# A change to a kernel

A Trainium2 kernel in raw Bass. Each change is traced through the code before it is run; then its result is given, and at the end why.

## The inputs

From the reference program:

~~~python
D_MODEL = 1024
BATCH = 1
SEQ = 512
DEPTH = 2
N_META = 16
ROPE_THETA = 500000.0
EPS = 1e-6
Q_BLOCK = 128
CHUNK = 128
NEG = -1e30
MLA_HEADS = 8
MLA_NOPE = 64
MLA_ROPE = 32
MLA_QK = MLA_NOPE + MLA_ROPE
MLA_V = 64
MLA_Q_RANK = 384
MLA_KV_RANK = 256
SSD_HEADS = 8
SSD_HEAD_DIM = 64
SSD_INNER = SSD_HEADS * SSD_HEAD_DIM
SSD_GROUPS = 2
SSD_STATE = 64
SSD_CONV = 5
SSD_CONV_CH = SSD_INNER + 2 * SSD_GROUPS * SSD_STATE
DIFF_HEADS = 4
DIFF_QK = 64
DIFF_V = 2 * DIFF_QK
DIFF_ROPE = DIFF_QK // 4
MLSTM_HEADS = 4
MLSTM_QK = 64
MLSTM_V = 128
D_MIX = MLA_HEADS * MLA_V + SSD_INNER + DIFF_HEADS * DIFF_V + MLSTM_HEADS * MLSTM_V
D_FF = -(-8 * D_MODEL // (3 * 256)) * 256
IN_COLS = sum(IN_SPLITS)
kernel_name = 'hybrid_mla_ssd_diff_mlstm_encoder'
~~~

The reference program's inputs, by name, type and shape:

~~~text
x: float32 [1, 512, 1024]
meta_tokens: float32 [16, 1024]
attn_norm_g: float32 [2, 1024]
w_in: float32 [2, 1024, 5056]
mla_q_norm_g: float32 [2, 384]
mla_kv_norm_g: float32 [2, 256]
mla_w_uq: float32 [2, 384, 768]
mla_w_ukv: float32 [2, 256, 1024]
mla_q_head_g: float32 [2, 96]
mla_k_head_g: float32 [2, 96]
mla_out_g: float32 [2, 512]
ssd_conv_w: float32 [2, 5, 768]
ssd_conv_b: float32 [2, 768]
ssd_dt_bias: float32 [2, 2, 8]
ssd_a_log: float32 [2, 2, 8]
ssd_d: float32 [2, 8]
ssd_norm_g: float32 [2, 512]
diff_q_head_g: float32 [2, 64]
diff_k_head_g: float32 [2, 64]
diff_lambda: float32 [2, 4, 64]
diff_out_g: float32 [2, 128]
mlstm_i_bias: float32 [2, 2, 4]
mlstm_f_bias: float32 [2, 2, 4]
mlstm_out_g: float32 [2, 128]
w_out: float32 [2, 2048, 1024]
ffn_norm_g: float32 [2, 1024]
w_ffn_in: float32 [2, 1024, 5632]
w_ffn_out: float32 [2, 2816, 1024]
~~~

## The kernel

This version passes the check below. Parts that the changes do not touch are left out, as marked.

~~~python
from contextlib import ExitStack
import numpy as np
import concourse.bass as bass
from concourse import mybir
FP32 = mybir.dt.float32
FP32R = mybir.dt.float32r
ALU = mybir.AluOpType
ACT = mybir.ActivationFunctionType
AX = mybir.AxisListType
DEPTH, D_MODEL, N_META, SEQ = 2, 1024, 16, 512
EPS, NEG = 1e-6, -1e30
P = 128
T = N_META + SEQ
HALF = T // 2
KD = D_MODEL // P
TILES = [(i * P, min(P, T - i * P)) for i in range(-(-T // P))]
NT = len(TILES)
WIDE = NT * P
MLA_H, MLA_NOPE, MLA_ROPE, MLA_V = 8, 64, 32, 64
MLA_QK = MLA_NOPE + MLA_ROPE
MLA_ROWS = MLA_NOPE + 48
Q_RANK, KV_RANK = 384, 256
SSD_H, SSD_P, SSD_G, SSD_N, TAPS = 8, 64, 2, 64, 5
DIFF_H, DIFF_QK, DIFF_V, DIFF_ROPE = 4, 64, 128, 16
ML_H, ML_QK, ML_V = 4, 64, 128
D_FF = 2816
KF = D_FF // P
KM = 16
XS, BM, CM, MISC, ZT, MO, DQ, DK, MQ, MK, MV, CQ, CKV, DV = 0, 4, 5, 6, 7, 11, 15, 19, 23, 25, 27, 31, 34, 36
N_IN = 40
G_SSD, G_ML = 15, 31
SLOT = KD * P
S_OUT1, S_OUT2 = N_IN, N_IN + KD
S_FIN = N_IN + 2 * KD
S_FOUT = S_FIN + 2 * KF
N_SLOT = S_FOUT + 3 * KD
RAW = 2
PARTS = 2
N_RAW = N_SLOT + 1
UQ_HEADS = 3
G_OUT1, G_OUT2, G_FIN, G_FOUT = N_IN, N_IN + KD, N_IN + 2 * KD, N_IN + 2 * KD + 2 * KF
N_GROUP = G_FOUT + KD
CHUNKS_SSD = ((0, 0), (0, 2), (2, 4), (4, 6), (6, 8))
CHUNKS_ML = ((0, 0), (0, 1), (1, 3), (3, 4), (4, 8))
CHUNKS_DIFF = ((0, 2), (2, 4), (4, 6), (6, 7), (7, 8))
LATE_CHUNKS = ((0, 0), (0, 0), (0, 0), (0, 3), (3, 8))
NDEC = 2 * SSD_H + 2 * ML_H
C_ML, C_DT, C_NM = 2 * SSD_H, NDEC, NDEC + 2 * SSD_H
NCOL = C_NM + 2 * ML_H
def layout(fields):
    at, out = 0, {}
    for name, n in fields:
        out[name] = (at, at + n)
        at += n
    return out, at
CONST, N_CONST = layout([("ones", P), ("ident", P), ("mask", 6 * P), ("ones_h", P), ("perm_d", P), ("cos_d", T), ("sin_d", T),
                         ("cos_m", T), ("sin_m", T), ("rowsel", NDEC), ("lin_rs", NCOL), ("lin_i", NCOL), ("lin_sp", NCOL),
                         ("sign", 1)])
PARAM, N_PARAM = layout([("attn_g", KD), ("ffn_g", KD), ("q_g", 3), ("kv_g", 2), ("qh_g", 1), ("kh_g", 1), ("mla_out_g", 4),
# ... lines 60 to 62 left out
STEPS_SSD, STEPS_ML, STEPS = 2 * SSD_H * NT, 2 * ML_H * NT, 2 * (SSD_H + ML_H) * NT
N_ATT_M = MLA_H * NT
N_ATT = N_ATT_M + 2 * DIFF_H * NT
SQ_D, SQ_S, SQ_C, SQ_M = 0, 8, 12, 17
N_SQ = SQ_M + 2 * MLA_H
RS_A, RS_D, RS_S, RS_C, RS_M, RS_F = 0, 1, 9, 10, 12, 12 + 2 * MLA_H
N_RS = RS_F + 1
JOB_UNITS = {4: (SQ_C, 3, RS_C), 6: (SQ_C + 3, 2, RS_C + 1)}
TR_X, TR_MV, TR_OM, TR_DV, TR_OA, TR_OD = range(0, 6 * NT, NT)
class Signal:
    def __init__(self, sem, per):
        self.sem, self.per = sem, per
    def at(self, layer, k):
        return layer * self.per + k
def trunk(nc, x_t, w_stream, w_heads, params, consts, out):
    ctx = ExitStack()
    with ctx:
        def sb(name, shape, dtype=FP32):
            return ctx.enter_context(nc.sbuf_tensor(name, shape, dtype))
        def overlaid(name, shape, dtype, at):
            return nc.alloc_sbuf_tensor_at(name, shape, dtype, offset=at)
        def signal(name, per):
            return Signal(ctx.enter_context(nc.semaphore(name)), per)
# ... lines 86 to 88 left out
        proj_r = overlaid("proj_r", [P, N_IN * T], FP32R, proj_at)
        mix = sb("mix", [P, KM * T], FP32R)
        raw = sb("raw", [P, RAW, SLOT])
        parts_at = nc.sbuf_base
        parts = sb("parts", [P, PARTS, 2, SLOT], FP32R)
        w_head = overlaid("w_head", [P, 4, SLOT], FP32, parts_at)
        o_at = nc.sbuf_base
        o_tok = sb("o_tok", [P, NT, 512])
        o_tok_r = overlaid("o_tok_r", [P, 4 * T], FP32R, o_at)
        v_tok = sb("v_tok", [P, NT * ML_H * (ML_V + 1)])
        sq = sb("sq", [P, 2, T])
        rstd = sb("rstd", [P, T])
        rstd2 = sb("rstd2", [P, T])
        ebuf = sb("ebuf", [P, 2, T])
        mbuf = sb("mbuf", [P, 2, WIDE])
        qh = sb("qh", [P, 2, WIDE])
        kh = sb("kh", [P, 2, T])
        rows = qh[:, 0, 0:T]
        sel_r = sb("sel_r", [P, NDEC], FP32R)
        cols = sb("cols", [P, NT, NCOL])
        enm = sb("enm", [P, NT, 2 * ML_H])
        con = sb("con", [P, N_CONST])
        par = sb("par", [P, DEPTH, N_PARAM])
        sums = sb("sums", [P, 4])
        negmax = sb("negmax", [P, 2])
# ... lines 114 to 125 left out
        pb = ctx.enter_context(nc.psum_tensor("pb", [P, 8, 512], FP32))
        def C(name, rows_=slice(0, P)):
            return con[rows_, CONST[name][0]:CONST[name][1]]
        def par_at(layer, name, i=0, n=1, rows_=slice(0, P)):
            a = PARAM[name][0] + i
            return par[rows_, layer, a:a + n]
        def tile_of(buf, k, a=0, b=T, rows_=slice(0, P)):
            return buf[rows_, k * T + a:k * T + b]
        def halves(ap):
            return ap.rearrange("p (a b) -> p a b", b=HALF)
        def pair(p, rows_=slice(0, P)):
            return pb[rows_, 2 * p:2 * p + 2, 0:HALF]
        def span(p, width, rows_):
            return pair(p, rows_) if width == T else pb[rows_, 2 * p, 0:width]
        def like(ap, width):
            return halves(ap) if width == T else ap
        def token_major(buf, tile0):
            return buf[:, tile0 * T:tile0 * T + NT * 512].rearrange("p (i f) -> p i f", f=512)
        x_tok = v_tok[:, 0:NT * 512].rearrange("p (i f) -> p i f", f=512)
        v_ml = v_tok[:, :].rearrange("p (i h v) -> p i h v", h=ML_H, v=ML_V + 1)
        o_ml = o_dif = o_tok
        v_mla = v_dif = x_tok
        def cb(g, j, a, b, rows_):
            if j == NT - 1:
                return (qh[rows_, 1, a:b], kh[rows_, 1, a:b])[g]
            return tile_of(proj, (MV, DV)[g] + j, a, b, rows_)
        def xg_parts(k):
            return tile_of(mix, k), tile_of(mix, KD + k)
        def ffn_parts(k):
            return tile_of(proj_r, DQ + k), tile_of(proj_r, DQ + KD + k)
        MIXED = [ZT + f for f in range(4)] + [MO + f for f in range(4)] + [CQ + f for f in range(4)] + [DV + f for f in range(4)]
        def mixed_parts(k):
            return tile_of(mix, k), tile_of(proj_r, MIXED[k])
        def head_rows(hd):
            a = 64 * (hd % 2)
            return slice(a, a + 64), slice(64 - a, 128 - a)
        def stacked(hd):
            return range(MQ + 3 * (hd % 2), MQ + 3 * (hd % 2) + 3)
        def stacked_ml(hd):
            return (XS + 3, DV + 2, DV + 3) if hd % 2 else (XS, XS + 1, XS + 2)
        def act_parts(k):
            lead = tile_of(proj_r, k if k < DQ else k + KM)
            rest = tile_of(mix, k) if k < KM else tile_of(proj_r, N_IN - 2 + k - KM) if k < KM + 2 else tile_of(o_tok_r, k - KM - 2)
            return lead, rest
        def rng(d, j):
            return (TILES[j][0], T) if d == 0 else (0, TILES[j][0] + TILES[j][1])
        def runs(lo, hi):
            return [(lo, hi)] if hi <= HALF or lo >= HALF else [(lo, HALF), (HALF, hi)]
        def mask(d, j):
            a = 0 if d == 0 else P + (NT - 1) * P - TILES[j][0]
            lo, hi = rng(d, j)
            c = CONST["mask"][0] + a
            return con[0:TILES[j][1], c:c + hi - lo]
        def unit(u):
            if u < 2 * SSD_H:
                return u // 2, u % 2, (u % 2) * SSD_H + u // 2
            v = u - 2 * SSD_H
            return v // 2, v % 2, 2 * SSD_H + (v % 2) * ML_H + v // 2
        def att(n):
            if n < N_ATT_M:
                hd, i = n // NT, n % NT
                return (qh[0:MLA_ROWS, hd % 2, i * P:(i + 1) * P], kh[0:MLA_ROWS, hd % 2, :],
                        lambda j: v_mla[0:TILES[j][1], j, hd * MLA_V:(hd + 1) * MLA_V], MLA_V, MLA_QK ** -0.5, i, hd)
            hd, i = (n - N_ATT_M) // NT, (n - N_ATT_M) % NT
            r = slice(64 * (hd % 2), 64 * (hd % 2) + 64)
            return (tile_of(proj, DQ + hd // 2, i * P, (i + 1) * P, r), tile_of(proj, DK + hd // 2, rows_=r),
                    lambda j: v_dif[0:TILES[j][1], j, (hd // 2) * DIFF_V:(hd // 2 + 1) * DIFF_V], DIFF_V, DIFF_QK ** -0.5, i, hd)
        def out1_part(n):
            if n < N_ATT_M:
                return (0, n - (N_ATT_M - KD)) if n >= N_ATT_M - KD else None
            return 2 + (n - N_ATT_M) // KD, (n - N_ATT_M) % KD
        def prepare(prep, n, stages=range(5)):
            hd, i = n // NT, n % NT
            stage, ahead = ((3, 1), (4, 1), (0, 2), (1, 2), (2, 2))[i]
            if hd + ahead < MLA_H and stage in stages:
                prep(stage, hd + ahead)
        def opening(value, turned_out, prep):
            order = [value, value, prep, prep, value, value, prep, value, prep, turned_out, turned_out, prep,
                     turned_out, turned_out, prep, prep, turned_out, prep]
            for k, step in enumerate(order):
                c = order[:k].count(step)
                if step == prep:
                    step(c % NT, c // NT)
                else:
                    step(c)
        TURN, TAIL_O = 4, 5
        def bank_pair(g):
            if G_SSD <= g < G_ML:
                return 2
            if G_ML <= g < G_OUT2:
                return 3
            return 1 + g % 3
        def raw_slot(layer, s):
            return (layer * N_RAW + s + (s >= N_IN)) % RAW
        def slot_end(g):
            return g + 1 if g < G_FOUT else S_FOUT + 3 * (g - G_FOUT + 1)
# ... lines 222 to 277 left out
        v_ready = signal("v_ready", NT)
        p_ps = signal("p_ps", 2 * MLA_H)
        p_copy = signal("p_copy", 2 * MLA_H)
        s_ps = signal("s_ps", N_ATT)
        stacks = signal("stacks", ML_H + 2 * DIFF_H)
        max_ready = signal("max_ready", N_ATT)
        p_ready = signal("p_ready", N_ATT)
        t_ps = signal("t_ps", N_ATT)
        tail_ps = signal("tail_ps", N_ATT)
        pt_main = signal("pt_main", N_ATT)
        pt_tail = signal("pt_tail", N_ATT)
        o_ps = signal("o_ps", N_ATT)
        o_evac = signal("o_evac", N_ATT)
        lam_sum = signal("lam_sum", 1)
        lam_exp = signal("lam_exp", 1)
        gsilu = signal("gsilu", KF)
        act_ready = signal("act_ready", KF)
        stored = signal("stored", 0)
        dve_chain = signal("dve_chain", 0)
        pool_chain = signal("pool_chain", 0)
# ... lines 298 to 309 left out
            def released(r):
                l, s = r // N_RAW, r % N_RAW
                return (v_ps.sem, v_ps.at(l, NT)) if s == N_IN else (split.sem, split.at(l, s + 1 if s < N_IN else s))
# ... lines 313 to 327 left out
        def _(pool):
            nc.gpsimd.memset(v_tok[:, :], 0.0).then_inc(cleared.sem, 1)
            nc.gpsimd.memset(mbuf[:, :, :], 0.0).then_inc(cleared.sem, 1)
            nc.gpsimd.memset(qh[:, :, :], 0.0).then_inc(cleared.sem, 1)
            nc.gpsimd.memset(cols[:, :, :], 0.0).then_inc(cleared.sem, 1)
            nc.gpsimd.memset(o_tok[:, :, :], 0.0).then_inc(cleared.sem, 1)
            def rest(l, s):
                n = l * N_SLOT + s
                w = raw[:, raw_slot(l, s), :]
                pool.wait_ge(lead_ready.sem, n + 1)
                nc.gpsimd.tensor_tensor(parts[:, n % PARTS, 1, :], w, parts[:, n % PARTS, 0, :].bitcast(FP32),
                                        ALU.subtract).then_inc(split.sem, 1)
            chained = [0]
            def link(ins):
                chained[0] += 1
                ins.then_inc(pool_chain.sem, 1)
                pool.wait_ge(pool_chain.sem, chained[0])
            def rotate(l, e):
                buf, half = (qh, kh)[e % 2][:, e // 2 % 2, 0:T], MLA_ROPE // 2
                first, second, both = slice(64, 64 + half), slice(96, 96 + half), slice(MLA_NOPE, MLA_ROWS)
                pool.wait_ge(rs_used.sem, rs_used.at(l, 11 + e + 1))
                link(nc.gpsimd.tensor_tensor(rstd[second, :], buf[first, :], C("sin_m", first), ALU.mult))
                link(nc.gpsimd.tensor_tensor(rstd[first, :], buf[second, :], C("sin_m", second), ALU.mult))
                link(nc.gpsimd.tensor_tensor(buf[both, :], buf[both, :], C("cos_m", both), ALU.mult))
                nc.gpsimd.tensor_tensor(buf[both, :], buf[both, :], rstd[both, :], ALU.add).then_inc(roped.sem, 1)
                pool.wait_ge(roped.sem, roped.at(l, 8 + e + 1))
            def stack(l, hd, done, buffers, fixed_tile, moving_tile):
                own, across = head_rows(hd)
                both, lead, other = buffers
                fixed, moving = tile_of(proj, fixed_tile, rows_=own), tile_of(proj, moving_tile, rows_=own)
                link(nc.gpsimd.tensor_scalar(both[own, :], fixed, 1.0, None, ALU.mult))
                link(nc.gpsimd.tensor_tensor(both[across, :], fixed, both[own, :].bitcast(FP32), ALU.subtract))
                link(nc.gpsimd.tensor_scalar(lead[own, :], moving, 1.0, None, ALU.mult))
                link(nc.gpsimd.tensor_scalar(lead[across, :], moving, 1.0, None, ALU.mult))
                nc.gpsimd.tensor_tensor(other[own, :], moving, lead[own, :].bitcast(FP32), ALU.subtract).then_inc(stacks.sem, 1)
                pool.wait_ge(stacks.sem, stacks.at(l, done))
            def stack_dif(l, hd):
                pool.wait_ge(s_ps.sem, s_ps.at(l, N_ATT_M + max(hd - 1, 0) * NT))
                stack(l, hd, ML_H + hd + 1, [tile_of(proj_r, t) for t in stacked(hd)], DQ + hd // 2, DK + hd // 2)
            def stack_ml(l, hd):
                pool.wait_ge(evac.sem, evac.at(l, MK + hd // 2 + 1))
                pool.wait_ge(y_gated.sem, y_gated.at(l, 6 if hd == 0 else SSD_H))
                pool.wait_ge(qk_ps.sem, qk_ps.at(l, max(hd - 1, 0) * 2 * NT))
                stack(l, hd, hd + 1, [tile_of(proj_r, t) for t in stacked_ml(hd)], MK + hd // 2, MQ + hd // 2)
            def mixed_split(l, k):
                lead, other = mixed_parts(k)
                nc.gpsimd.tensor_scalar(lead, tile_of(proj, MIXED[k]), 1.0, None, ALU.mult).then_inc(mixed_lead.sem, 1)
                pool.wait_ge(mixed_lead.sem, mixed_lead.at(l, k + 1))
                nc.gpsimd.tensor_tensor(other, tile_of(proj, MIXED[k]), lead.bitcast(FP32), ALU.subtract).then_inc(mixed.sem, 1)
# ... lines 377 to 428 left out
        def _(pe):
            def product(p, lhs_t, rhs, start, stop, rows_=slice(0, P)):
                for a in range(2):
                    last = nc.tensor.matmul(pb[rows_, 2 * p + a, 0:HALF], lhs_t, rhs[:, a * HALF:(a + 1) * HALF],
                                            start=start, stop=stop)
                return last
            def norm_sum(l, s0, n, p, rows_=slice(0, P), ones="ones"):
                for k in range(n):
                    pe.wait_ge(sq_ready.sem, sq_ready.at(l, s0 + k + 1))
                    product(p, C(ones, rows_), sq[rows_, (s0 + k) % 2, :], k == 0, k == n - 1).then_inc(sq_used.sem, 1)
            def residual_sum(l, count):
                pe.wait_ge(added.sem, added.at(l, count * KD))
                product(0, C("ones"), rstd2, True, True).then_inc(res_sum.sem, 1)
# ... lines 442 to 458 left out
            def dense(l, g, operand):
                pe.wait_ge(evac.sem, evac.at(l, max(g - 2, 0)))
                split_product(l, g, 0, KF if g >= G_FOUT else KD, operand)
            def beside(l, g, j, operand, chunks):
                if chunks[j][0] == 0 and chunks[j][1] > 0:
                    pe.wait_ge(evac.sem, evac.at(l, g))
                split_product(l, g, *chunks[j], operand)
            def row_bcast(l, u, p):
                pe.wait_ge(e_raw.sem, e_raw.at(l, u * NT))
                r = C("rowsel")[:, unit(u)[2]:unit(u)[2] + 1].to_broadcast([P, P])
                if u == 0:
                    product(p, r, rows, True, True).then_inc(rowb.sem, 1)
                else:
                    pe.wait_ge(rows_split.sem, rows_split.at(l, 2))
                    r = sel_r[:, unit(u)[2]:unit(u)[2] + 1].to_broadcast([P, P])
                    product(p, r, tile_of(proj_r, BM), True, False)
                    product(p, r, tile_of(proj_r, CM), False, True).then_inc(rowb.sem, 1)
            def out_transposes(l, idx, src, i):
                b = 4 + idx % 2
                pe.wait_ge(tr_evac.sem, tr_evac.at(l, max(idx - 1, 0)))
                for f in range(4):
                    last = src(b, f, i)
                last.then_inc(tr_ready.sem, 1)
            def to_tokens(tile0):
                def one(b, f, i):
                    a, w = TILES[i]
                    return nc.tensor.transpose(pb[0:w, b, f * P:(f + 1) * P], tile_of(proj, tile0 + f, a, a + w), C("ident"))
                return one
            def to_features(buf):
                def one(b, f, i):
                    w = TILES[i][1]
                    return nc.tensor.transpose(pb[:, b, f * P:f * P + w], buf[0:w, i, f * P:(f + 1) * P],
                                               C("ident")[0:w, 0:w])
                return one
            for l in range(DEPTH):
# ... lines 494 to 608 left out
                w_uv = raw[:, n_uv % RAW, :]
                pe.wait_ge(nd_evac.sem, nd_evac.at(l, 2 * ML_H))
                pe.wait_ge(rs_used.sem, rs_used.at(l, 11))
                def v_product(i):
                    a, wd = TILES[i]
                    pe.wait_ge(v_ready.sem, v_ready.at(l, max(i - 1, 0)))
                    for c in range(2):
                        last = nc.tensor.matmul(pb[0:wd, 4 + i % 2, 0:512], tile_of(proj, CKV + c, a, a + wd),
                                                w_uv[:, c * 512:(c + 1) * 512], start=(c == 0), stop=(c == 1))
                    last.then_inc(v_ps.sem, 1)
                def prep(stage, hd):
                    side = stage // 3
                    e = 2 * hd + side
                    rws = slice(0, MLA_ROWS)
                    if stage in (0, 3):
                        pe.wait_ge(rs_ready.sem, rs_ready.at(l, RS_M + e))
                    if stage == 0:
                        pe.wait_ge(head_in[1 + hd // UQ_HEADS].sem, 16 * (l + 1))
                    if stage in (0, 1):
                        w = w_head[:, 1 + hd // UQ_HEADS, :]
                        o = (hd % UQ_HEADS) * 3 * MLA_ROWS
                        for c in ((0,), (1, 2))[stage]:
                            last = product(3, w[:, o + c * MLA_ROWS:o + (c + 1) * MLA_ROWS], tile_of(proj, CQ + c), c == 0, c == 2, rws)
                        if stage == 1:
                            last.then_inc(p_ps.sem, 1)
                    elif stage == 3:
                        pe.wait_ge(head_in[0].sem, 16 * (l + 1))
                        for c in range(2):
                            o = (2 * hd + c) * MLA_NOPE
                            last = product(3, w_head[:, 0, o:o + MLA_NOPE], tile_of(proj, CKV + c), c == 0, c == 1, slice(0, MLA_NOPE))
                        last.then_inc(p_ps.sem, 1)
                    else:
                        pe.wait_ge(p_copy.sem, p_copy.at(l, e + 1))
                        norm_sum(l, SQ_M + e, 1, 3, rws)
                def scores(n):
# ... lines 644 to 647 left out
                    if n < N_ATT_M:
                        product(n % 2, q, k, True, True).then_inc(s_ps.sem, 1)
                        return
                    pe.wait_ge(stacks.sem, stacks.at(l, ML_H + hd + 1))
                    c, lead, other = stacked(hd)
                    c = c * T + i * P
                    own = head_rows(hd)[0]
                    product(n % 2, proj_r[:, c:c + P], tile_of(proj_r, lead), True, False)
                    product(n % 2, proj_r[own, c:c + P], tile_of(proj_r, other, rows_=own), False, True).then_inc(s_ps.sem, 1)
                def turn(n):
                    pe.wait_ge(p_ready.sem, p_ready.at(l, n + 1))
                    pe.wait_ge(o_evac.sem, o_evac.at(l, max(n - 1, 0)))
                    pe.wait_ge(pt_tail.sem, pt_tail.at(l, n))
                    a, w = TILES[-1]
                    nc.tensor.transpose(pb[0:w, TAIL_O, 0:P], ebuf[:, n % 2, a:a + w], C("ident")).then_inc(tail_ps.sem, 1)
                    pe.wait_ge(pt_main.sem, pt_main.at(l, n))
                    for j, (a, w) in enumerate(TILES[:-1]):
                        last = nc.tensor.transpose(pb[:, TURN, j * P:(j + 1) * P], ebuf[:, n % 2, a:a + w], C("ident"))
                    last.then_inc(t_ps.sem, 1)
                def values(n):
                    _, _, v, dv, _, _, _ = att(n)
                    pe.wait_ge(pt_main.sem, pt_main.at(l, n + 1))
                    pe.wait_ge(pt_tail.sem, pt_tail.at(l, min(n + 2, N_ATT_M if n < N_ATT_M else N_ATT)))
                    pe.wait_ge(o_evac.sem, o_evac.at(l, n))
                    for j, (_, w) in enumerate(TILES):
                        last = nc.tensor.matmul(pb[:, TAIL_O, P:P + dv], mbuf[0:w, n % 2, j * P:(j + 1) * P],
                                                v(j), start=(j == 0), stop=(j == NT - 1))
                    last.then_inc(o_ps.sem, 1)
                def mlstm_turned(i):
                    pe.wait_ge(v_ready.sem, v_ready.at(l, NT))
                    pe.wait_ge(oscaled.sem, oscaled.at(l, i + 1))
                    out_transposes(l, TR_OM + i, to_features(o_ml), i)
                def first_prep(stage, hd):
                    pe.wait_ge(evac.sem, evac.at(l, N_IN))
                    prep(stage, hd)
                opening(v_product, mlstm_turned, first_prep)
# ... lines 684 to 717 left out
                beside(l, G_OUT2 - 1, 0, mixed_parts, ((0, KD),))
                pe.wait_ge(o_evac.sem, o_evac.at(l, N_ATT))
                for i in range(NT):
                    pe.wait_ge(oscaled.sem, oscaled.at(l, 2 * NT + i + 1))
                    out_transposes(l, TR_OD + i, to_features(o_dif), i)
                pe.wait_ge(tr_evac.sem, tr_evac.at(l, TR_OD + NT))
                pe.wait_ge(p_ready.sem, p_ready.at(l, N_ATT))
                pe.wait_ge(evac.sem, evac.at(l, G_OUT2))
                for k in range(KD):
# ... lines 727 to 746 left out
        def _(act):
            chained = [0]
            def link(ins):
                chained[0] += 1
                ins.then_inc(act_chain.sem, 1)
                act.wait_ge(act_chain.sem, chained[0])
            def square(l, s, src, rows_=slice(0, P)):
                act.wait_ge(sq_used.sem, sq_used.at(l, max(s - 1, 0)))
                nc.scalar.activation(halves(sq[rows_, s % 2, :]), src, ACT.Square).then_inc(sq_ready.sem, 1)
            def residual_square(l, s, k):
                n = KD * s + k
                act.wait_ge(added.sem, added.at(l, max(n - 1, 0)))
                nc.scalar.activation(halves(sq[:, k % 2, :]), halves(h[:, k, :]), ACT.Square).then_inc(res_sq.sem, 1)
            def residual_rstd(l, s):
                act.wait_ge(res_sum.sem, res_sum.at(l, s + 1))
                link(nc.scalar.activation(halves(rstd[:, :]), pair(0), ACT.Ln, scale=1.0 / D_MODEL, bias=eps[:, :]))
                nc.scalar.activation(rstd[:, :], rstd[:, :], ACT.Exp, scale=-0.5).then_inc(rs_ready.sem, 1)
            def rsqrt(l, s, p, n, dst, rows_=slice(0, P)):
                act.wait_ge(sq_used.sem, sq_used.at(l, s))
                link(nc.scalar.activation(halves(dst[rows_, :]), pair(p, rows_), ACT.Ln, scale=1.0 / n, bias=eps[rows_, :]))
                nc.scalar.activation(dst[rows_, :], dst[rows_, :], ACT.Exp, scale=-0.5).then_inc(rs_ready.sem, 1)
            def exps(l, n):
                u, j = n // NT, n % NT
                lo, hi = rng(unit(u)[1], j)
                e = ebuf[0:TILES[j][1], n % 2, 0:hi - lo]
                act.wait_ge(e_raw.sem, e_raw.at(l, n + 1))
                nc.scalar.activation(e, e, ACT.Exp).then_inc(e_exp.sem, 1)
            def out_squares(l, base, buf, width_rows=None):
                for i in range(NT):
                    if i >= 2:
                        act.wait_ge(ored.sem, ored.at(l, base + i - 1))
                    nc.scalar.activation(ebuf[:, i % 2, 0:512], buf[:, i, :], ACT.Square).then_inc(osq.sem, 1)
            def out_rstd(l, which, groups):
                act.wait_ge(ored.sem, ored.at(l, (which + 1) * NT))
                link(nc.scalar.activation(hs[:, 0:groups * NT], hs[:, 0:groups * NT], ACT.Ln, scale=groups / 512.0, bias=eps[:, :]))
                nc.scalar.activation(hs[:, 0:groups * NT], hs[:, 0:groups * NT], ACT.Exp, scale=-0.5).then_inc(orstd.sem, 1)
            def softmax(l, n):
                scale = att(n)[4]
                act.wait_ge(max_ready.sem, max_ready.at(l, n + 1))
                act.wait_ge(t_ps.sem, t_ps.at(l, max(n - 1, 0)))
                act.wait_ge(o_evac.sem, o_evac.at(l, max(n - 3, 0)))
                nc.scalar.activation(halves(ebuf[:, n % 2, :]), pair(n % 2), ACT.Exp, scale=scale, bias=negmax[:, n % 2:n % 2 + 1],
                                     accum_out=sums[:, n % 4:n % 4 + 1]).then_inc(p_ready.sem, 1)
            def turned(l, n):
                act.wait_ge(t_ps.sem, t_ps.at(l, n + 1))
                act.wait_ge(o_ps.sem, o_ps.at(l, max(n - 1, 0)))
                nc.scalar.activation(mbuf[:, n % 2, 0:512], pb[:, TURN, 0:512], ACT.Copy).then_inc(pt_main.sem, 1)
            def lead(l, s):
                l, s = l + s // N_SLOT, s % N_SLOT
                if l == DEPTH:
                    return
                n, r = l * N_SLOT + s, l * N_RAW + s + (s >= N_IN)
                act.wait_ge(loaded[r % RAW].sem, 16 * (r // RAW + 1))
                if n >= PARTS:
                    act.wait_ge(w_used.sem, n - PARTS + 1)
                if s == N_IN:
                    act.wait_ge(p_ps.sem, p_ps.at(l, 2 * MLA_H))
                nc.scalar.activation(parts[:, n % PARTS, 0, :], raw[:, r % RAW, :], ACT.Copy).then_inc(lead_ready.sem, 1)
            act.wait_ge(par_in.sem, 16)
            act.wait_ge(eps_ready.sem, 1)
# ... lines 807 to 862 left out
                def tile_square(s, g):
                    act.wait_ge(evac.sem, evac.at(l, g + 1))
                    square(l, SQ_C + s, halves(tile_of(proj, g)))
# ... lines 866 to 886 left out
                def prep(stage, hd):
                    side = stage // 3
                    e = 2 * hd + side
                    if stage in (1, 3):
                        act.wait_ge(p_copy.sem, p_copy.at(l, e + 1))
                        act.wait_ge(sq_used.sem, sq_used.at(l, SQ_M + e - 1))
                        nc.scalar.activation(sq[rws, (SQ_M + e) % 2, :], (qh, kh)[side][rws, hd % 2, 0:T],
                                             ACT.Square).then_inc(sq_ready.sem, 1)
                    elif stage in (2, 4):
                        act.wait_ge(rs_used.sem, rs_used.at(l, 11 + e))
                        rsqrt(l, SQ_M + e + 1, 3, MLA_QK, rstd2, rws)
# ... lines 898 to 945 left out
        def _(dve):
            chained = [0]
            def link(ins):
                chained[0] += 1
                ins.then_inc(dve_chain.sem, 1)
                dve.wait_ge(dve_chain.sem, chained[0])
            def gains(l, k, name, dst):
                lead, rest = dst(k)
                g = par_at(l, name, k)
                link(nc.vector.tensor_scalar(lead, h[:, k, :], g, None, ALU.mult))
                nc.vector.scalar_tensor_tensor(out=rest, in0=h[:, k, :], scalar=g, in1=lead.bitcast(FP32), op0=ALU.mult,
                                               op1=ALU.subtract).then_inc(xg_ready.sem, 1)
            def add_square(l, s, k):
                n = KD * s + k
                dve.wait_ge(res_sq.sem, res_sq.at(l, n + 1))
                if k:
                    dve.wait_ge(added.sem, added.at(l, n))
                    nc.vector.tensor_tensor(rstd2[:, :], rstd2[:, :], sq[:, k % 2, :], ALU.add).then_inc(added.sem, 1)
                else:
                    nc.vector.tensor_copy(rstd2[:, :], sq[:, 0, :]).then_inc(added.sem, 1)
            def mixed_split(l, k):
                lead, rest = mixed_parts(k)
                link(nc.vector.tensor_copy(lead, tile_of(proj, MIXED[k])))
                nc.vector.tensor_tensor(rest, tile_of(proj, MIXED[k]), lead.bitcast(FP32), ALU.subtract).then_inc(mixed.sem, 1)
            def scale_out(l, g, dst):
                dve.wait_ge(w_used.sem, w_used.at(l, slot_end(g)))
                nc.vector.tensor_tensor(halves(dst), pair(bank_pair(g)), halves(rstd[:, :]), ALU.mult).then_inc(evac.sem, 1)
            def residual(l, g, k):
                dve.wait_ge(w_used.sem, w_used.at(l, slot_end(g)))
                nc.vector.tensor_tensor(halves(h[:, k, :]), halves(h[:, k, :]), pair(bank_pair(g)), ALU.add).then_inc(evac.sem, 1)
# ... lines 976 to 991 left out
            def normed(l, src, gain, rows_=slice(0, P), count=True):
                ins = nc.vector.scalar_tensor_tensor(out=src, in0=src, scalar=gain, in1=rstd2[rows_, :], op0=ALU.mult, op1=ALU.mult)
                return ins.then_inc(rs_used.sem, 1) if count else ins
            def from_transposes(l, idx, dst, i, f_major=False, op=None):
                dve.wait_ge(tr_ready.sem, tr_ready.at(l, idx + 1))
                w = TILES[i][1]
                b = 4 + idx % 2
                src = pb[:, b, :].rearrange("p (f t) -> p f t", f=4)[:, :, 0:w] if f_major else pb[0:w, b, 0:512]
                op(dst, src).then_inc(tr_evac.sem, 1)
            def copy(dst, src):
                return nc.vector.tensor_copy(dst, src)
            def feature_block(buf, tile0, i):
                a, w = TILES[i]
                return buf[:, tile0 * T:(tile0 + 4) * T].rearrange("p (f t) -> p f t", t=T)[:, :, a:a + w]
# ... lines 1006 to 1042 left out
            def ssd_head(l, hd):
                own = head_rows(hd)[0]
                dve.wait_ge(m_used.sem, m_used.at(l, (hd + 1) * 2 * NT))
                x = halves(tile_of(proj, XS + hd // 2, rows_=own))
                nc.vector.scalar_tensor_tensor(out=x, in0=x, scalar=par_at(l, "ssd_d", hd, rows_=own), in1=pair(3, own),
                                               op0=ALU.mult, op1=ALU.add).then_inc(y_evac.sem, 1)
            def ssd_gate(l, hd):
                own = head_rows(hd)[0]
                z = tile_of(proj, ZT + hd // 2, rows_=own)
                dve.wait_ge(y_evac.sem, y_evac.at(l, hd + 1))
                nc.vector.tensor_tensor(z, z, tile_of(proj, XS + hd // 2, rows_=own), ALU.mult).then_inc(y_gated.sem, 1)
            def ml_unit(l, v):
                hd, d, _ = unit(2 * SSD_H + v)
# ... lines 1056 to 1071 left out
            def out_sums(l, which, groups):
                for i in range(NT):
                    dve.wait_ge(osq.sem, osq.at(l, which * NT + i + 1))
                    nc.vector.reduce_sum(hs[:, i * groups:(i + 1) * groups],
                                         ebuf[:, i % 2, 0:512].rearrange("p (g v) -> p g v", g=groups), axis=AX.X).then_inc(ored.sem, 1)
            def out_scales(l, which, groups, buf):
                dve.wait_ge(orstd.sem, orstd.at(l, which + 1))
                for i in range(NT):
                    o = buf[:, i, :].rearrange("p (g v) -> p g v", g=groups)
                    if groups == 1:
                        nc.vector.tensor_scalar(buf[:, i, :], buf[:, i, :], hs[:, i:i + 1], None, ALU.mult).then_inc(oscaled.sem, 1)
                    else:
                        nc.vector.tensor_tensor(o, o, hs[:, i * groups:(i + 1) * groups].unsqueeze(2).to_broadcast([P, groups, 512 // groups]),
                                                ALU.mult).then_inc(oscaled.sem, 1)
            def row_max(l, n):
                scale = att(n)[4]
                dve.wait_ge(s_ps.sem, s_ps.at(l, n + 1))
                dve.wait_ge(p_ready.sem, p_ready.at(l, max(n - 1, 0)))
                link(nc.vector.tensor_reduce(rowmax[:, n % 2:n % 2 + 1], pair(n % 2), AX.XY, ALU.max))
                nc.vector.tensor_scalar(negmax[:, n % 2:n % 2 + 1], rowmax[:, n % 2:n % 2 + 1], -scale, None,
                                        ALU.mult).then_inc(max_ready.sem, 1)
            def turned_tail(l, n):
                dve.wait_ge(tail_ps.sem, tail_ps.at(l, n + 1))
                dve.wait_ge(o_ps.sem, o_ps.at(l, max(n - 1, 0)))
                w = TILES[-1][1]
                nc.vector.tensor_copy(mbuf[0:w, n % 2, 512:WIDE], pb[0:w, TAIL_O, 0:P]).then_inc(pt_tail.sem, 1)
            def att_out(l, n):
                _, _, _, dv, _, i, hd = att(n)
                r = rsum[:, n % 2:n % 2 + 1]
                dve.wait_ge(p_ready.sem, p_ready.at(l, n + 1))
                link(nc.vector.reciprocal(r, sums[:, n % 4:n % 4 + 1]))
                src = pb[:, TAIL_O, P:P + dv]
                if n < N_ATT_M:
                    dve.wait_ge(o_ps.sem, o_ps.at(l, n + 1))
                    nc.vector.tensor_scalar(o_tok[:, i, hd * dv:(hd + 1) * dv], src, r, None, ALU.mult).then_inc(o_evac.sem, 1)
                else:
                    o = o_dif[:, i, (hd // 2) * dv:(hd // 2 + 1) * dv]
                    if hd % 2 == 0:
                        dve.wait_ge(o_ps.sem, o_ps.at(l, n + 1))
                        nc.vector.tensor_scalar(o, src, r, None, ALU.mult).then_inc(o_evac.sem, 1)
                    else:
                        link(nc.vector.tensor_tensor(r, r, neg_lam[:, :], ALU.mult))
                        dve.wait_ge(o_evac.sem, o_evac.at(l, n - NT + 1))
                        dve.wait_ge(o_ps.sem, o_ps.at(l, n + 1))
                        nc.vector.scalar_tensor_tensor(out=o, in0=src, scalar=r, in1=o, op0=ALU.mult, op1=ALU.add).then_inc(o_evac.sem, 1)
            nc.vector.memset(eps[:, :], EPS).then_inc(eps_ready.sem, 1)
            dve.wait_ge(par_in.sem, 16)
            for l in range(DEPTH):
# ... lines 1120 to 1177 left out
                for g in range(SSD_G):
                    for j, (_, w) in enumerate(TILES):
                        dve.wait_ge(cb_ps.sem, cb_ps.at(l, g * NT + j + 1))
                        nc.vector.tensor_copy(halves(cb(g, j, 0, T, slice(0, w))), pair(1 + (g * NT + j) % 2, slice(0, w))).then_inc(cb_ready.sem, 1)
                dve.wait_ge(cb_ready.sem, cb_ready.at(l, 2 * NT))
                sines = kh[:, 0, :]
# ... lines 1184 to 1213 left out
                for i in range(NT):
                    def by_head(dst, src):
                        return nc.vector.tensor_copy(dst, src.rearrange("p (h v) -> p h v", v=ML_V))
                    from_transposes(l, TR_MV + i, v_ml[0:TILES[i][1], i, :, 0:ML_V], i, op=by_head)
# ... lines 1218 to 1236 left out
                        for c in range(tiles):
                            normed(l, tile_of(proj, t0 + c), par_at(l, gain, c), count=(c == tiles - 1))
                ml_unit(l, 2 * ML_H - 1)
                scale_out(l, N_IN - 2, tile_of(proj, N_IN - 2))
                out_sums(l, 0, ML_H)
                scale_out(l, N_IN - 1, tile_of(proj, N_IN - 1))
                def value(i):
                    w = TILES[i][1]
                    dve.wait_ge(v_ps.sem, v_ps.at(l, i + 1))
                    nc.vector.tensor_copy(v_mla[0:w, i, :], pb[0:w, 4 + i % 2, :]).then_inc(v_ready.sem, 1)
                rws, kr = slice(0, MLA_ROWS), slice(MLA_NOPE, MLA_ROWS)
                def prep(stage, hd):
                    side = stage // 3
                    e = 2 * hd + side
                    buf = (qh, kh)[side]
                    if stage in (1, 3):
                        dve.wait_ge(s_ps.sem, s_ps.at(l, max(hd - 1, 0) * NT))
                        dve.wait_ge(p_ps.sem, p_ps.at(l, e + 1))
                        if side == 1:
                            nc.vector.tensor_copy(buf[kr, hd % 2, 0:T], tile_of(proj, MISC, rows_=kr))
                        m = slice(0, MLA_ROWS if side == 0 else MLA_NOPE)
                        nc.vector.tensor_copy(halves(buf[m, hd % 2, 0:T]), pair(3, m)).then_inc(p_copy.sem, 1)
                        dve.wait_ge(p_copy.sem, p_copy.at(l, e + 1))
                    elif stage in (2, 4):
                        dve.wait_ge(rs_ready.sem, rs_ready.at(l, RS_M + e + 1))
                        normed(l, buf[rws, hd % 2, 0:T], par_at(l, ("qh_g", "kh_g")[side], rows_=rws), rws)
                def mlstm_turned(i):
                    def gate(dst, src):
                        return nc.vector.scalar_tensor_tensor(out=dst, in0=src, scalar=par_at(l, "ml_out_g"), in1=dst,
                                                              op0=ALU.mult, op1=ALU.mult)
                    if i == 0:
                        dve.wait_ge(o_sig.sem, o_sig.at(l, 4))
                    from_transposes(l, TR_OM + i, feature_block(proj, MO, i), i, True, gate)
                def value_and_scales(i):
                    value(i)
                    if i == 1:
                        out_scales(l, 0, ML_H, o_ml)
                opening(value_and_scales, mlstm_turned, prep)
                row_max(l, 0)
                for n in range(N_ATT_M):
                    hd, i = n // NT, n % NT
                    if n + 1 < N_ATT_M:
                        row_max(l, n + 1)
                    turned_tail(l, n)
                    prepare(prep, n, (1, 3))
                    if n >= 1:
                        att_out(l, n - 1)
                    prepare(prep, n, (2, 4))
                att_out(l, N_ATT_M - 1)
                residual(l, G_OUT1, 0)
                for i in range(NT):
                    from_transposes(l, TR_DV + i, v_dif[0:TILES[i][1], i, :], i, op=copy)
                out_sums(l, 1, 1)
                out_scales(l, 1, 1, o_tok)
                residual(l, G_OUT1 + 1, 1)
                for i in range(NT):
                    def by_gain(dst, src, i=i):
                        return nc.vector.tensor_tensor(dst, src, par_at(l, "mla_out_g", 0, 4).unsqueeze(2).to_broadcast([P, 4, TILES[i][1]]), ALU.mult)
                    from_transposes(l, TR_OA + i, feature_block(proj, CQ, i), i, True, by_gain)
                row_max(l, N_ATT_M)
                for n in range(N_ATT_M, N_ATT):
                    if n + 1 < N_ATT:
                        row_max(l, n + 1)
                    turned_tail(l, n)
                    g, k = out1_part(n)
                    if k == KD - 1:
                        residual(l, G_OUT1 + g, g)
                    if n > N_ATT_M:
                        att_out(l, n - 1)
                att_out(l, N_ATT - 1)
                out_sums(l, 2, DIFF_H)
                out_scales(l, 2, DIFF_H, o_dif)
                residual(l, G_OUT2 - 1, KD - 1)
                for i in range(NT):
                    def scaled(dst, src):
                        return nc.vector.tensor_scalar(dst, src, gain_d[:, :], None, ALU.mult)
                    from_transposes(l, TR_OD + i, feature_block(proj, DV, i), i, True, scaled)
                dve.wait_ge(tr_evac.sem, tr_evac.at(l, TR_OD + NT))
                dve.wait_ge(mixed.sem, mixed.at(l, KD + 4))
                for k in range(KD + 4, KM):
                    mixed_split(l, k)
                for k in range(KD):
                    residual(l, G_OUT2 + k, k)
                    dve.wait_ge(evac.sem, evac.at(l, G_OUT2 + k + 1))
                    gains(l, k, "ffn_g", ffn_parts)
                    add_square(l, 1, k)
                dve.wait_ge(rs_ready.sem, rs_ready.at(l, RS_F + 1))
                for j in range(KF):
                    if j >= 2:
                        dve.wait_ge(act_ready.sem, act_ready.at(l, j - 1))
                    scale_out(l, G_FIN + 2 * j, ebuf[:, j % 2, :])
                    scale_out(l, G_FIN + 2 * j + 1, mbuf[:, j % 2, 0:T])
                    dve.wait_ge(gsilu.sem, gsilu.at(l, j + 1))
                    dve.wait_ge(evac.sem, evac.at(l, G_FIN + 2 * j + 2))
                    prod = ebuf[:, j % 2, :]
                    link(nc.vector.tensor_tensor(prod, prod, mbuf[:, j % 2, 0:T], ALU.mult))
                    lead, rest = act_parts(j)
                    link(nc.vector.tensor_copy(lead, prod))
                    nc.vector.tensor_tensor(rest, prod, lead.bitcast(FP32), ALU.subtract).then_inc(act_ready.sem, 1)
                for k in range(KD):
                    residual(l, G_FOUT + k, k)
                    if l + 1 < DEPTH and k:
                        add_square(l + 1, 0, k - 1)
def _columns():
    cq, ckv, kr, z = 0, 384, 640, 672
    xbc, dt, dq = 1184, 1952, 1968
    dk, dv, mq, mk, mv, mo, mi, mf = 2480, 2992, 3504, 3760, 4016, 4528, 5040, 5048
    run = lambda a, n: list(range(a, a + n))
    misc = run(dt, 16) + run(mf, 8) + [-1] * 8 + [-1] * 16 + run(mi, 8) + [-1] * 8 + run(kr, 16) + [-1] * 16 + run(kr + 16, 16) + [-1] * 16
    return np.array(run(xbc, 768) + misc + run(z, 512) + run(mo, 512) + run(dq, 512) + run(dk, 512) + run(mq, 256)
                    + run(mk, 256) + run(mv, 512) + run(cq, 384) + run(ckv, 256) + run(dv, 512))
_HALF = MLA_ROPE // 2
_HEAD = np.array(list(range(MLA_ROPE, MLA_QK)) + list(range(_HALF)) + [MLA_QK] * 16 + list(range(_HALF, MLA_ROPE)))
def _padded(x):
    return np.concatenate([x, np.zeros(x.shape[:-1] + (1,), x.dtype)], -1)[..., _HEAD]
# ... lines 1352 to 1356 left out
    v_at = N_IN
# ... lines 1358 to 1366 left out
        for hd in range(MLA_H):
# ... lines 1368 to 1382 left out
    def put(name, v, rows_=P):
        s, e = PARAM[name]
        for l in range(DEPTH):
            out[0:rows_, l, s:e] = v(l)
# ... lines 1387 to 1424 left out
def _constants():
    f = np.float32
    out = np.zeros((P, N_CONST), f)
    def put(name, v):
        s, e = CONST[name]
        out[0:v.shape[0], s:e] = v
# ... lines 1431 to 1441 left out
    FW, BW, MF, MB = 0, 32, 64, 96
# ... lines 1443 to 1456 left out
def kernel(**inputs):
# ... lines 1458 to 1470 left out
    args = [nc.dram_tensor(n, v.shape, FP32, kind="ExternalInput").ap() for n, v in arrays.items()]
    out = nc.dram_tensor("out_t", (P, KD, SEQ), FP32, kind="ExternalOutput").ap()
# ... lines 1473 to 1477 left out
~~~

## The check

Each version is built for the chip and then run in the instruction-level simulator with its race detector on. The run must end, and the outputs must be finite and agree with the reference within bounds. A version can fail by a data race, a semaphore race, a deadlock, NaN or inf, wrong values, a read of memory that it has not written, or a refusal by the build. The simulator fills memory that was never written with NaN and refuses most reads of bytes that still belong to an earlier tile. The race detector takes semaphore waits and drains, with what follows from them, as order. Queue order serves between TensorE's matmuls and transposes, except in the row-tile case below; on another engine it does not order a compute instruction's write after an earlier compute instruction's read, whatever the distance. It also counts as data races, when nothing orders them, two engines on one PSUM bank and 32-partition quadrant, reads included; two matmuls from different row tiles of one tiling mode into one bank and quadrant; and two Pool instructions in which different Q7 cores both read or both write the same 16 partitions, the cores being counted from each operand's start partition. A wait on an engine's compute instruction covers its earlier compute instructions. Most reads of SBUF or PSUM bytes last written under another tensor's name are refused, padding included.

## Change 1, to the kernel above

~~~diff
--- before.py
+++ after.py
@@ -95,12 +95,16 @@
         o_at = nc.sbuf_base
         o_tok = sb("o_tok", [P, NT, 512])
         o_tok_r = overlaid("o_tok_r", [P, 4 * T], FP32R, o_at)
+        v_at = nc.sbuf_base
         v_tok = sb("v_tok", [P, NT * ML_H * (ML_V + 1)])
+        v_tok_r = overlaid("v_tok_r", [P, NT * ML_H * (ML_V + 1)], FP32R, v_at)
         sq = sb("sq", [P, 2, T])
         rstd = sb("rstd", [P, T])
         rstd2 = sb("rstd2", [P, T])
         ebuf = sb("ebuf", [P, 2, T])
+        m_at = nc.sbuf_base
         mbuf = sb("mbuf", [P, 2, WIDE])
+        mbuf_r = overlaid("mbuf_r", [P, 2, WIDE], FP32R, m_at)
         qh = sb("qh", [P, 2, WIDE])
         kh = sb("kh", [P, 2, T])
         rows = qh[:, 0, 0:T]
@@ -144,7 +148,13 @@
         x_tok = v_tok[:, 0:NT * 512].rearrange("p (i f) -> p i f", f=512)
         v_ml = v_tok[:, :].rearrange("p (i h v) -> p i h v", h=ML_H, v=ML_V + 1)
         o_ml = o_dif = o_tok
-        v_mla = v_dif = x_tok
+        v_lead = v_tok_r[:, 0:NT * 512].rearrange("p (i f) -> p i f", f=512)
+        v_rest = proj_r[:, XS * T:XS * T + NT * 512].rearrange("p (i f) -> p i f", f=512)
+        def p_parts(b, j, rows_):
+            a, e = (0, (NT - 1) * P) if j is None else (j * P, (j + 1) * P)
+            if j == NT - 1:
+                return mbuf_r[rows_, b, a:e], tile_of(proj_r, CM, b * P, (b + 1) * P, rows_)
+            return mbuf_r[rows_, b, a:e], tile_of(proj_r, MV + 2 + b, a, e, rows_)
         def cb(g, j, a, b, rows_):
             if j == NT - 1:
                 return (qh[rows_, 1, a:b], kh[rows_, 1, a:b])[g]
@@ -185,11 +195,11 @@
             if n < N_ATT_M:
                 hd, i = n // NT, n % NT
                 return (qh[0:MLA_ROWS, hd % 2, i * P:(i + 1) * P], kh[0:MLA_ROWS, hd % 2, :],
-                        lambda j: v_mla[0:TILES[j][1], j, hd * MLA_V:(hd + 1) * MLA_V], MLA_V, MLA_QK ** -0.5, i, hd)
+                        slice(hd * MLA_V, (hd + 1) * MLA_V), MLA_V, MLA_QK ** -0.5, i, hd)
             hd, i = (n - N_ATT_M) // NT, (n - N_ATT_M) % NT
             r = slice(64 * (hd % 2), 64 * (hd % 2) + 64)
             return (tile_of(proj, DQ + hd // 2, i * P, (i + 1) * P, r), tile_of(proj, DK + hd // 2, rows_=r),
-                    lambda j: v_dif[0:TILES[j][1], j, (hd // 2) * DIFF_V:(hd // 2 + 1) * DIFF_V], DIFF_V, DIFF_QK ** -0.5, i, hd)
+                    slice((hd // 2) * DIFF_V, (hd // 2 + 1) * DIFF_V), DIFF_V, DIFF_QK ** -0.5, i, hd)
         def out1_part(n):
             if n < N_ATT_M:
                 return (0, n - (N_ATT_M - KD)) if n >= N_ATT_M - KD else None
@@ -285,6 +295,7 @@
         t_ps = signal("t_ps", N_ATT)
         tail_ps = signal("tail_ps", N_ATT)
         pt_main = signal("pt_main", N_ATT)
+        pt_rest = signal("pt_rest", N_ATT)
         pt_tail = signal("pt_tail", N_ATT)
         o_ps = signal("o_ps", N_ATT)
         o_evac = signal("o_evac", N_ATT)
@@ -660,18 +671,21 @@
                     pe.wait_ge(pt_tail.sem, pt_tail.at(l, n))
                     a, w = TILES[-1]
                     nc.tensor.transpose(pb[0:w, TAIL_O, 0:P], ebuf[:, n % 2, a:a + w], C("ident")).then_inc(tail_ps.sem, 1)
-                    pe.wait_ge(pt_main.sem, pt_main.at(l, n))
+                    pe.wait_ge(pt_rest.sem, pt_rest.at(l, n))
                     for j, (a, w) in enumerate(TILES[:-1]):
                         last = nc.tensor.transpose(pb[:, TURN, j * P:(j + 1) * P], ebuf[:, n % 2, a:a + w], C("ident"))
                     last.then_inc(t_ps.sem, 1)
                 def values(n):
                     _, _, v, dv, _, _, _ = att(n)
-                    pe.wait_ge(pt_main.sem, pt_main.at(l, n + 1))
+                    pe.wait_ge(pt_rest.sem, pt_rest.at(l, n + 1))
                     pe.wait_ge(pt_tail.sem, pt_tail.at(l, min(n + 2, N_ATT_M if n < N_ATT_M else N_ATT)))
                     pe.wait_ge(o_evac.sem, o_evac.at(l, n))
                     for j, (_, w) in enumerate(TILES):
-                        last = nc.tensor.matmul(pb[:, TAIL_O, P:P + dv], mbuf[0:w, n % 2, j * P:(j + 1) * P],
-                                                v(j), start=(j == 0), stop=(j == NT - 1))
+                        p_lead, p_rest = p_parts(n % 2, j, slice(0, w))
+                        o = pb[:, TAIL_O, P:P + dv]
+                        nc.tensor.matmul(o, p_lead, v_lead[0:w, j, v], start=(j == 0), stop=False)
+                        nc.tensor.matmul(o, p_lead, v_rest[0:w, j, v], start=False, stop=False)
+                        last = nc.tensor.matmul(o, p_rest, v_lead[0:w, j, v], start=False, stop=(j == NT - 1))
                     last.then_inc(o_ps.sem, 1)
                 def mlstm_turned(i):
                     pe.wait_ge(v_ready.sem, v_ready.at(l, NT))
@@ -790,7 +804,7 @@
             def turned(l, n):
                 act.wait_ge(t_ps.sem, t_ps.at(l, n + 1))
                 act.wait_ge(o_ps.sem, o_ps.at(l, max(n - 1, 0)))
-                nc.scalar.activation(mbuf[:, n % 2, 0:512], pb[:, TURN, 0:512], ACT.Copy).then_inc(pt_main.sem, 1)
+                nc.scalar.activation(p_parts(n % 2, None, slice(0, P))[0], pb[:, TURN, 0:512], ACT.Copy).then_inc(pt_main.sem, 1)
             def lead(l, s):
                 l, s = l + s // N_SLOT, s % N_SLOT
                 if l == DEPTH:
@@ -1090,11 +1104,19 @@
                 link(nc.vector.tensor_reduce(rowmax[:, n % 2:n % 2 + 1], pair(n % 2), AX.XY, ALU.max))
                 nc.vector.tensor_scalar(negmax[:, n % 2:n % 2 + 1], rowmax[:, n % 2:n % 2 + 1], -scale, None,
                                         ALU.mult).then_inc(max_ready.sem, 1)
+            def two_parts(lead, rest, src):
+                link(nc.vector.tensor_copy(lead, src))
+                return nc.vector.tensor_tensor(rest, src, lead.bitcast(FP32), ALU.subtract)
             def turned_tail(l, n):
                 dve.wait_ge(tail_ps.sem, tail_ps.at(l, n + 1))
                 dve.wait_ge(o_ps.sem, o_ps.at(l, max(n - 1, 0)))
                 w = TILES[-1][1]
-                nc.vector.tensor_copy(mbuf[0:w, n % 2, 512:WIDE], pb[0:w, TAIL_O, 0:P]).then_inc(pt_tail.sem, 1)
+                lead, rest = p_parts(n % 2, NT - 1, slice(0, w))
+                two_parts(lead, rest, pb[0:w, TAIL_O, 0:P]).then_inc(pt_tail.sem, 1)
+            def turned_rest(l, n):
+                dve.wait_ge(pt_main.sem, pt_main.at(l, n + 1))
+                lead, rest = p_parts(n % 2, None, slice(0, P))
+                nc.vector.tensor_tensor(rest, pb[:, TURN, 0:512], lead.bitcast(FP32), ALU.subtract).then_inc(pt_rest.sem, 1)
             def att_out(l, n):
                 _, _, _, dv, _, i, hd = att(n)
                 r = rsum[:, n % 2:n % 2 + 1]
@@ -1243,7 +1265,7 @@
                 def value(i):
                     w = TILES[i][1]
                     dve.wait_ge(v_ps.sem, v_ps.at(l, i + 1))
-                    nc.vector.tensor_copy(v_mla[0:w, i, :], pb[0:w, 4 + i % 2, :]).then_inc(v_ready.sem, 1)
+                    two_parts(v_lead[0:w, i, :], v_rest[0:w, i, :], pb[0:w, 4 + i % 2, :]).then_inc(v_ready.sem, 1)
                 rws, kr = slice(0, MLA_ROWS), slice(MLA_NOPE, MLA_ROWS)
                 def prep(stage, hd):
                     side = stage // 3
@@ -1279,13 +1301,16 @@
                         row_max(l, n + 1)
                     turned_tail(l, n)
                     prepare(prep, n, (1, 3))
+                    turned_rest(l, n)
                     if n >= 1:
                         att_out(l, n - 1)
                     prepare(prep, n, (2, 4))
                 att_out(l, N_ATT_M - 1)
                 residual(l, G_OUT1, 0)
                 for i in range(NT):
-                    from_transposes(l, TR_DV + i, v_dif[0:TILES[i][1], i, :], i, op=copy)
+                    def parts_of_v(dst, src, i=i):
+                        return two_parts(dst, v_rest[0:TILES[i][1], i, :], src)
+                    from_transposes(l, TR_DV + i, v_lead[0:TILES[i][1], i, :], i, op=parts_of_v)
                 out_sums(l, 1, 1)
                 out_scales(l, 1, 1, o_tok)
                 residual(l, G_OUT1 + 1, 1)
@@ -1301,6 +1326,7 @@
                     g, k = out1_part(n)
                     if k == KD - 1:
                         residual(l, G_OUT1 + g, g)
+                    turned_rest(l, n)
                     if n > N_ATT_M:
                         att_out(l, n - 1)
                 att_out(l, N_ATT - 1)
~~~

### Trace

1. Hunks in order.
 - `v_tok_r` and `mbuf_r` are FP32R overlays at `v_at` and `m_at`.
 - `v_lead` is 2560 columns of `v_tok_r`. `v_rest` is 2560 columns of `proj_r` from `XS`. `p_parts` gives leads in `mbuf_r`, and rests in `proj_r` tiles `MV + 2 + b` (29, 30) or in `CM` columns `b*128`.
 - `att` returns a column slice instead of a lambda.
 - New signal `pt_rest`, per 80.
 - `turn` and `values` wait on `pt_rest` in place of `pt_main`; `values` issues three matmuls per key tile, 15 in all, into bank 5.
 - ACT `turned` writes the FP32R lead.
 - DVE gains `two_parts` and `turned_rest`; `turned_tail`, `value` and the TR_DV evacuation become two instructions.
 - `turned_rest` is placed in both attention loops.

2. Space and overlay addresses. No new bytes are allocated. Could an overlay start off its base tensor? `v_at` follows `o_tok` (5·512·4 = 10240 B). `v_tok` is 10320 B, not a multiple of 32, but `sq` comes next. From `sq` to `m_at` the sizes are 4224, 2112, 2112 and 4224 B, all multiples of 32 (and 12672 of 64), so `m_at` is as aligned as the start of `sq`. The base is read just before each tensor is allocated.

3. Does `v_rest` collide with live data? Columns 0 to 2559 cover tiles 0–3 and the first 448 columns of tile 4 (2112 to 2559). `CM` starts at 2640, so the tail rests do not overlap it. Earlier users of those tiles are `stacked_ml` (tiles 0–3) and the `BM` operand of `row_bcast`, all read by PE. DVE `value(i)` waits `v_ps.at(l, i + 1)`, an increment on a PE matmul issued after `pe.wait_ge(nd_evac.sem, nd_evac.at(l, 2 * ML_H))`. The Trainium skill's TensorE page says matmuls complete in program order, so those reads are over. Pool's stacking writes precede PE's reads through `stacks`. In FFN, `act_parts` leads 0–14 overwrite the region only after PE groups that follow `values`.

4. Do tiles 29 and 30 belong to something else? `stacked(hd)` is 23–25 or 26–28 (`MQ` is 23), so it stops one short of 29. For i = 4, operand `c:c+P` starting in tile 26 runs into 27 only. Old V data in tiles 29 and 30 was read by TR_MV transposes, PE work older than `tail_ps`, on which DVE waits first. `ffn_parts` reaches 23–30, but `gains` comes after a residual on a PE group that follows the last `values`. `CM` was last read by `row_bcast`; `turned_tail(0)` waits `tail_ps`, later on PE.

5. Shapes and names. Main: `mbuf_r[:, b, 0:512]` against `pb[:, 4, 0:512]`, rest `[128, 512]`. Tail: w = 16, lead `[16, 128]` at 512:640, rest `[16, 128]` in `CM`. For j = 4 `values` reads rows 0:16 only, exactly those written. `v_lead` and `v_rest` rows 0:w are written by `value` or `parts_of_v` under the same names. Layer 1 reuses `v_tok` and `mbuf`: FFN rewrites `mbuf` 0:528 under its own name, leaving 528:640 of rows 0:16 named `mbuf_r`, outside a width of T. The ones columns of `v_ml` lie in bytes `x_tok` shares; the lines that refresh them are left out.

6. Operand legality. `turned_rest` and the second half of `two_parts` each take one PSUM input and one SBUF input; the PSUM page of the Trainium skill allows at most one PSUM tensor input on VectorE. Outputs are 4-byte in SBUF. The FP32R matmuls have FP32R on both sides, 128 stationary columns, and 64 or 128 moving columns. `start` is true only on j = 0's first matmul, `stop` only on j = 4's third. Row start is 0 for w = 128 and w = 16, so no two sit in different row positions.

7. Bank 4. ACT reads it in `turned(n)`; DVE reads it after `pt_main` n+1. PE rewrites it in `turn(n+1)` after `pt_rest` n+1, the increment on that DVE read. Before TR_OD, `o_evac` N_ATT comes from DVE after its last `turned_rest`. After MLA, `values(39)` has waited `pt_rest` 40. The exact place of TR_DV on PE is in lines left out, but it alternates into bank 5, which holds the output of `values(39)`.

8. Bank 5. The tail is read twice; `pt_tail` rides on the second read. `values(n)` waits `pt_tail` n+2, so tail n+1 is evacuated before the 15 matmuls write. `turn(n)` waits `o_evac` n−1 and `pt_tail` n.

9. Write-after-read on two slots. n = 2 reuses slot 0: ACT `turned(2)` waits `o_ps` 1, which is `values(0)`, itself after `pt_rest` 1; both the PE read and DVE's `lead.bitcast` read are covered. `turned_rest(2)` waits `pt_main` 3 and inherits that. `turned_tail(2)` waits `o_ps` 1 for both tail buffers. The last trip, n = 79, waits `o_ps` 78, i.e. `values(77)`, the same slot. For `parts_of_v`, `att_out(39)` has waited `o_ps` 40.

10. Can `turned_rest(n)`, placed before `att_out(n - 1)`, close a cycle? It needs `turned(n)`, which needs `turn(n)` and `values(n-2)`. `turn(n)` needs `pt_rest` n (`turned_rest(n-1)`), `o_evac` n−1 (`att_out(n-2)`, a trip earlier) and `p_ready` n+1. At n = 0 every such target is zero; at n = 1, `turn(1)` needs `pt_rest` 1 from trip 0. `values(n-1)` needs `pt_tail` n+1, already made, and it follows `turn(n)`.

11. Preparation steps: ACT stages 1 and 3 wait `p_copy`, which DVE issues in `prepare(prep, n, (1, 3))` ahead of `turned_rest`. Stages 2 and 4 on ACT need `rs_used` from earlier trips and PE's sum. In the diff loop `residual` sits ahead of `turned_rest`; might its PE part be queued behind `turn(n+1)`, which waits `pt_rest` n+1? The old `turn(n+1)` already waited `o_evac` n, and that `att_out(n - 1)` follows the same residual, so the part must precede it. ACT's order of `softmax` and `turned` is in lines left out; a `softmax` two ahead of `turned` would be one way to stick.

12. Values. Lead·lead, lead·rest and rest·lead are summed; only rest·rest is dropped, a second-order residue. `link` orders the copy before the subtraction.

13. Weighing: no printed line gives a fault. The riskiest access is the rest of P in tiles 29/30 and DVE's second read of bank 4, closed by `pe.wait_ge(pt_rest.sem, pt_rest.at(l, n))` and the `o_ps` wait in `turned`. The remaining risk is the unseen ACT and PE loop order. The forecast is a pass.

Verdict before the run: it passes the check (chance of passing: 82 in 100).

### Result

The version read memory that it had not written, or went out of bounds.

~~~text
RuntimeError: Attempt to read data for sbuf tensor mbuf (id: 21) accessed memory that's potentially conflicting with
  - mbuf_r_53 (line 83, 
~~~

## Trying a fix

The message names a read through `mbuf` (id 21) of bytes held by `mbuf_r_53`; its line 83 belongs to that overlay, and the text is cut before any address. In change 1 `p_parts` makes `turned_tail` write the tail lead to `mbuf_r` columns 512:640, rows 0:16. FFN rewrites only 0:528 as `mbuf`, so 528:640 keep the other name. Only the opening memset writes that padding as `mbuf`; a left-out layer 1 matmul over 128-column blocks likely reads it. The padding must never change name. Placing the tail lead in the free `CM` columns 256:512 does that without a new clearing step and its waits. Elsewhere, `turned` writes 0:512, which FFN covers; `v_tok_r` ends at column 2560, and its bytes are likely rewritten before layer 1 reads them.

~~~diff
--- before.py
+++ after.py
@@ -154,5 +154,5 @@
             a, e = (0, (NT - 1) * P) if j is None else (j * P, (j + 1) * P)
             if j == NT - 1:
-                return mbuf_r[rows_, b, a:e], tile_of(proj_r, CM, b * P, (b + 1) * P, rows_)
+                return tile_of(proj_r, CM, (2 + b) * P, (3 + b) * P, rows_), tile_of(proj_r, CM, b * P, (b + 1) * P, rows_)
             return mbuf_r[rows_, b, a:e], tile_of(proj_r, MV + 2 + b, a, e, rows_)
         def cb(g, j, a, b, rows_):
~~~

The overlay now writes `mbuf` bytes only in columns 0:512, all renamed by FFN before layer 1. Tail rests take `CM` columns 0:256 and leads 256:512, inside its 528; the `tail_ps` and `o_ps` waits cover both, and no byte is added. The remaining risk is a left-out user of `CM` during attention, or a name conflict on `v_tok` or a race that the first error hid. A pass is likelier. Chance of passing: 82 in 100.

The patched version passed the check.

The run confirms that keeping `turned_tail` off columns 512:640 cures the refusal; it does not name the reader, which the try guessed from left-out lines, as it did that `CM` is free and that only the opening memset writes the padding as `mbuf` (the patched version was not run on a chip). No part of the change is given up. "The padding must never change name" is too strong: naming it `mbuf` again before layer 1 would also serve. "`v_tok_r` ends at column 2560" is false: it has 2580 columns, and `v_lead` ends at 2560.

## Why change 1 failed

The check's text gives the rule: most reads of bytes last written under another tensor's name are refused, padding included. Before the change `turned_tail` wrote `mbuf[0:w, n % 2, 512:WIDE]`, so the names matched. Likely only the check objects: both names are the same bytes, and the passing kernel left finite stale probabilities there and still agreed with the reference. The failing version was not run on a chip.

The trace in hindsight. Step 5 reached the exact bytes and dropped them with the words "outside a width of T". It assumed, without a line, that every later reader of `mbuf` stays within T. The check's words "padding included" call for a reader by reader answer.

The printed code cast doubt on that assumption. `mbuf` is declared `[P, 2, WIDE]`, and Pool clears all of it at the start. The old attention did not need that clear: `turned` and `turned_tail` wrote every byte that `values` read. The clear therefore pointed to some other reader of unwritten columns. The reader's own line is not printed, so the step should have ended as an open risk.

Step 13 then said "no printed line gives a fault" and placed the remaining risk in the ACT and PE loop order, leaving the renamed padding out. The count in step 3 that keeps `v_rest` below `CM` holds, and the patched version rests on the same tile. Three small slips did no harm: step 3 leaves out of the earlier users of tiles 0–3 `ssd_head` and `ssd_gate`, which use them on DVE and whose work Pool's stacking waits for through `y_gated`; in step 10, `turn(0)` waits for `p_ready` 1, so not every target is zero at n = 0, and in step 5 the last of the 20 ones columns, 2579, lies past the 2560 columns of `x_tok`.

To carry over. When writes to a buffer move to an overlay under a new name, list the bytes that later writes under the old name do not cover, and look for any later reader of the old name over the full padded width, in the same layer and in the next. A whole-buffer clear at the start is a sign that such a reader may exist.
